# A change to a kernel

A Trainium2 kernel in Tile for eight cores. Each change is traced through the code before it is run; then its result is given, and at the end why.

## The inputs

From the reference program:

~~~python
D_MODEL = 1024
BATCH = 1
SEQ = 512
DEPTH = 1
HGRN_HEADS = 4
HGRN_HEAD_DIM = 128
HGRN_WIDTH = HGRN_HEADS * HGRN_HEAD_DIM
HGRN_CHUNK = 64
FOX_HEADS = 8
FOX_HEAD_DIM = 64
FOX_WIDTH = FOX_HEADS * FOX_HEAD_DIM
FOX_QBLOCK = 128
PEER_HEADS = 8
PEER_DK = 256
PEER_DK_HALF = PEER_DK // 2
N_KEYS = 128
N_EXPERTS = N_KEYS * N_KEYS
PEER_TOPK = 16
PEER_CHUNK = 128
RMS_EPS = 1e-6
_IN_SIZES = (HGRN_WIDTH, HGRN_WIDTH, HGRN_WIDTH, HGRN_WIDTH,
             FOX_WIDTH, FOX_WIDTH, FOX_WIDTH, FOX_HEADS,
             D_MODEL, D_MODEL)
IN_WIDTH = sum(_IN_SIZES)
IN_SPLITS = tuple(int(v) for v in np.cumsum(_IN_SIZES)[:-1])
kernel_name = "hgrn2_fox_gated_peer_block"
_drawn_inputs = setup_float32
def setup_float32(seed: int = 0) -> dict:
    key = jax.random.key(0)
    ks = jax.random.split(key, 16)
    f32 = jnp.float32
    nrm = lambda k, shape, s: jax.random.normal(k, shape, f32) * s
    return {
        "x": nrm(ks[0], (BATCH, SEQ, D_MODEL), 1.0),
        "norm_mix_w": 1.0 + nrm(ks[1], (DEPTH, D_MODEL), 0.02),
        "w_in": nrm(ks[2], (DEPTH, D_MODEL, IN_WIDTH), D_MODEL ** -0.5),
        "hgrn_lb_logits": nrm(ks[3], (DEPTH + 1, HGRN_WIDTH), 0.5),
        "hgrn_norm_w": 1.0 + nrm(ks[4], (DEPTH, HGRN_WIDTH), 0.02),
        "fox_f_bias": 2.0 + nrm(ks[5], (DEPTH, FOX_HEADS), 0.5),
        "w_branch_hgrn": nrm(ks[6], (DEPTH, HGRN_WIDTH, D_MODEL), HGRN_WIDTH ** -0.5),
        "w_branch_fox": nrm(ks[7], (DEPTH, FOX_WIDTH, D_MODEL), FOX_WIDTH ** -0.5),
        "w_out": nrm(ks[8], (DEPTH, D_MODEL, D_MODEL), D_MODEL ** -0.5),
        "norm_ffn_w": 1.0 + nrm(ks[9], (DEPTH, D_MODEL), 0.02),
        "peer_w_q": nrm(ks[10], (DEPTH, D_MODEL, PEER_HEADS * PEER_DK), D_MODEL ** -0.5),
        "peer_sub_keys": nrm(ks[11], (DEPTH, PEER_HEADS, 2, N_KEYS, PEER_DK_HALF), PEER_DK_HALF ** -0.5),
        "peer_u": nrm(ks[12], (DEPTH, N_EXPERTS, D_MODEL), D_MODEL ** -0.5),
        "peer_v": nrm(ks[13], (DEPTH, N_EXPERTS, D_MODEL), 0.5),
        "norm_final_w": 1.0 + nrm(ks[14], (D_MODEL,), 0.02),
    }
def setup_float32(seed=0):
    import zlib
    import numpy as np
    out = dict(_drawn_inputs(seed))
    spreads = {}
    factors = {'hgrn_norm_w': 3.012, 'norm_final_w': 2.874}
    for name, (base, spread) in spreads.items():
        noise = np.random.default_rng([zlib.crc32(name.encode()), seed]).standard_normal(out[name].shape)
        drawn = base * np.exp(spread * noise) if base else spread * noise
        out[name] = __import__('jax').numpy.asarray(drawn.astype(out[name].dtype))
    for name, factor in factors.items():
        out[name] = (out[name] * factor).astype(out[name].dtype)
    return out
def setup_inputs():
    return {k: jnp.asarray(v).astype(jnp.bfloat16) for k, v in setup_float32(0).items()}
~~~

## The kernel

This version passes the check below. Parts that the changes do not touch are left out, as marked.

~~~python
import concourse.bass as bass
from concourse import mybir
from concourse.kernels.custom_comms.mesh import (
    tile_mesh_allgather_device,
    tile_mesh_alltoall_device,
    tile_mesh_einops_device,
    tile_mesh_reducescatter_device,
)
BF = mybir.dt.bfloat16
F32 = mybir.dt.float32
U32 = mybir.dt.uint32
A = mybir.AluOpType
AF = mybir.ActivationFunctionType
AX = mybir.AxisListType
RG = [list(range(8))]
ALL = ("core_a", "core_b", "hbm")
NQ = 4
def input_shard_spec():
    return {
        "hgrn_lb_logits": (None, ("core_a", "core_b")),
        "hgrn_norm_w": (None, ALL),
        "fox_f_bias": (None, ALL),
        "peer_w_q": (None, None, ALL),
        "peer_sub_keys": (None, ALL, None, None, None),
        "peer_u": (None, ALL, None),
        "peer_v": (None, ALL, None),
    }
def kernel(tc, ins, outs):
    nc = tc.nc
    V, S, G, PE, SP = nc.vector, nc.scalar, nc.gpsimd, nc.tensor, nc.sync
    pid = SP.partition_id()
    x = ins["x"]
    def later(inst, before):
        tc.add_manual_dep(inst.ins, before.ins.name, mybir.DependencyInfo(mybir.DependencyClass.NoSync, mybir.DependencyReason.DATA))
        return inst
    def after_dep(inst, before):
        tc.add_manual_dep(inst.ins, before.ins.name, mybir.DependencyInfo(mybir.DependencyClass.Sync, mybir.DependencyReason.DATA))
# ... lines 38 to 41 left out
    ):
        def bank(dt=F32, tag="mx"):
            n = 512 if dt == F32 else 1024
            return ps.tile([128, n], dt, tag=tag, name=tag, bufs={"mx": 4, "ut": 2, "v": 2}[tag])
        ident = keep.tile([128, 128], BF, name="ident")
        G.memset(ident[:], 1.0)
        G.affine_select(ident[:], ident[:], pattern=[[-1, 128]], compare_op=A.is_equal, fill=0.0, base=0, channel_multiplier=1)
        epst = keep.tile([128, 1], F32, name="epst")
        V.memset(epst[:], 1e-6)
        mhalf = keep.tile([128, 4], F32, name="mhalf")
# ... lines 52 to 56 left out
        mp = peer_cm.__enter__()
        xt = [mp.tile([128, 1024], BF, name=f"x{i}", tag=f"x{i}") for i in range(4)]
        wn8 = mp.tile([8, 128], BF, name="wn8")
# ... lines 60 to 63 left out
        wst = mp.tile([128, 8, 712], BF, name="wst")
        wv = mp.tile([128, 8, 192], BF, name="wv")
        def wcols(off, n):
            return w_in[0, :, bass.ds(off, n)].rearrange("(k p) c -> p k c", p=128)
        head = (pid // 2) * 128
        par = (pid % 2) * 64
        SP.dma_start(out=wst[:, :, 200:328], in_=wcols(head + 512, 128))
        SP.dma_start(out=wst[:, :, 328:456], in_=wcols(head, 128))
        SP.dma_start(out=wst[:, :, 0:64], in_=wcols(pid * 64 + 2560, 64))
        SP.dma_start(out=wst[:, :, 64:65], in_=wcols(pid + 3584, 1))
        SP.dma_start(out=wst[:, :, 72:136], in_=wcols(pid * 64 + 2048, 64))
        SP.dma_start(out=wst[:, :, 136:200], in_=wcols(pid * 64 + 1536, 64))
        SP.dma_start(out=wv[:, :, 0:64], in_=wcols(head + 1088 - par, 64))
        SP.dma_start(out=wv[:, :, 64:128], in_=wcols(pid * 64 + 1024, 64))
        SP.dma_start(out=wv[:, :, 128:192], in_=wcols(pid * 64 + 3072, 64))
        SP.dma_start(out=wst[:, :, 456:584], in_=wcols(pid * 128 + 3592, 128))
        SP.dma_start(out=wst[:, :, 584:712], in_=wcols(pid * 128 + 4616, 128))
        lbt = mp.tile([128, 2], BF, name="lbt")
        S.dma_start(out=lbt[:], in_=ins["hgrn_lb_logits"].rearrange("a c -> c a"))
        nwt = mp.tile([128, 1], BF, name="nwt")
        S.dma_start(out=nwt[64:128, :], in_=ins["hgrn_norm_w"].rearrange("a c -> c a"))
        fbt = mp.tile([128, 1], BF, name="fbt")
        S.dma_start(out=fbt[64:65, :], in_=ins["fox_f_bias"][:, :])
        wq = keep.tile([128, 8, 256], BF, name="wq")
        SP.dma_start(out=wq[:], in_=ins["peer_w_q"][0].rearrange("(k p) n -> p k n", p=128))
        keys = keep.tile([128, 2, 128], BF, name="keys")
        SP.dma_start(out=keys[:], in_=ins["peer_sub_keys"][0, 0].rearrange("a n d -> n a d"))
        ut = keep.tile([128, 8, 2048], BF, name="ut")
        us = []
        def load_u(es, behind=None):
            for e in es:
                u = keep.tile([128, 1024], BF, tag="us", name="us", bufs=9)
                d = SP.dma_start(out=u[:], in_=ins["peer_u"][0, 128 * e:128 * e + 128, :])
                if behind is not None:
                    after_dep(d, behind)
                us.append(u)
        load_u(range(4))
        wab = mp.tile([128, 8, 1024], BF, name="wab")
        SP.dma_start(out=wab[0:64], in_=ins["w_branch_fox"][0].rearrange("(s p) n -> p s n", p=64))
        SP.dma_start(out=wab[64:128], in_=ins["w_branch_hgrn"][0].rearrange("(s p) n -> p s n", p=64))
        wout = mp.tile([128, 8, 1024], BF, name="wout")
        SP.dma_start(out=wout[:], in_=ins["w_out"][0].rearrange("(k p) n -> p k n", p=128))
        xown = mp.tile([128, 512], BF, name="xown")
        wfb = mp.tile([128, 512], BF, name="wfb")
        for hh in range(2):
            for q in range(NQ):
                SP.dma_start(out=xown[64 * hh + q:64 * hh + 64:4, :], in_=x[0, bass.ds(pid * 64 + 16 * q, 16), 512 * hh:512 * hh + 512])
            SP.dma_start(out=wfb[64 * hh:64 * hh + 64, :], in_=ins["norm_ffn_w"][0:1, 512 * hh:512 * hh + 512].partition_broadcast(64))
        load_u(range(4, 9))
        ones = mp.tile([128, 512], BF, name="ones")
        V.memset(ones[:], 1.0)
        pwarm = bank(F32, "v")
        def keep_warm(n):
            for _ in range(n):
                PE.matmul(pwarm[:], lhsT=ones[:, 0:128], rhs=ones[:], start=True, stop=True)
        keep_warm(7)
        xT = mp.tile([128, 8, 512], BF, name="xT")
        ssq = mp.tile([128, 4], F32, name="ssq")
        rst = mp.tile([128, 4], F32, name="rst")
        junk = mp.tile([128, 1024], BF, name="junk")
        identf = mp.tile([128, 128], F32, name="identf")
        fmask = mp.tile([128, 128], BF, name="fmask")
        V.memset(fmask[:], 0.0)
        hmask = mp.tile([128, 128], F32, name="hmask")
        V.memset(hmask[:], 0.0)
        for j in range(4):
            V.memset(hmask[32 * j:32 * j + 32, 32 * j:32 * j + 32], 1.0)
        V.tensor_copy(identf[:], ident[:])
        ident2 = mp.tile([128, 128], BF, name="ident2")
        V.tensor_scalar(ident2[:], ident[:], 2.0, None, op0=A.mult)
        onef = mp.tile([128, 128], F32, name="onef")
        V.memset(onef[:], 1.0)
        pwn = bank(BF, "ut")
        PE.transpose(pwn[:, 0:8], wn8[:], ident[0:8, 0:8])
        wcol = mp.tile([128, 8], BF, name="wcol")
        V.tensor_copy(wcol[:], pwn[:, 0:8])
        pts = []
        for i in range(4):
            S.activation(junk[:], xt[i][:], AF.Square, accum_out=ssq[:, i:i + 1])
            pt = bank(BF)
            for k in range(8):
                PE.transpose(pt[:, 128 * k:128 * k + 128], xt[i][:, 128 * k:128 * k + 128], ident[:])
            keep_warm(1)
            V.tensor_tensor(xT[:, :, 128 * i:128 * i + 128], pt[:].rearrange("p (k t) -> p k t", k=8), wcol[:].unsqueeze(2).to_broadcast([128, 8, 128]), op=A.mult)
        pair = mp.tile([128, 128], F32, name="pair")
        G.tensor_copy(pair[:, 0:64], identf[:, 0:64])
        G.tensor_copy(pair[:, 64:128], identf[:, 64:128])
        G.tensor_copy(pair[64:128, 0:64], identf[64:128, 64:128])
        G.tensor_copy(pair[0:64, 64:128], identf[0:64, 0:64])
        for j in range(4):
            r = slice(32 * j, 32 * j + 32)
            G.affine_select(hmask[r, r], hmask[r, r], pattern=[[1, 32]], compare_op=A.is_ge, fill=0.0, base=0, channel_multiplier=-1)
        G.affine_select(fmask[:], fmask[:], pattern=[[-1, 128]], compare_op=A.is_ge, fill=1e30, base=0, channel_multiplier=1)
        stb = mp.tile([128, 4, 128], BF, name="stb")
        def proj(lo, n, parts=1, tag="mx", behind=None):
            p = bank(F32, tag)
            w = 512 // parts
            for c in range(0, 512, w):
                for k in range(8):
                    mm = PE.matmul(p[0:n, c:c + w], lhsT=wst[:, k, lo:lo + n], rhs=xT[:, k, c:c + w], start=(k == 0), stop=(k == 7))
                    if behind is not None and c + k == 0:
                        later(mm, behind)
            return p
        pf = proj(200, 128, parts=2)
        pq = bank()
        for k in range(4):
            PE.matmul(pq[:], lhsT=wst[:, k, 328:456], rhs=xT[:, k, :], start=(k == 0), stop=False)
        prb = bank(F32, "ut")
        dg = mp.tile([128, 4, 128], F32, name="dg", tag="thf")
        V.tensor_scalar(rst[:], ssq[:], 1.0 / 1024, 1e-6, op0=A.mult, op1=A.add)
        G.tensor_tensor(rst[:], rst[:], mhalf[:], op=A.pow)
        for i in range(4):
            V.tensor_scalar(dg[:, i, :], identf[:], rst[:, i:i + 1], None, op0=A.mult)
            PE.matmul(prb[:, 128 * i:128 * i + 128], lhsT=onef[:], rhs=dg[:, i, :], start=True, stop=True)
        rbc = mp.tile([128, 512], F32, name="rbc")
        S.copy(rbc[:], prb[:])
        for k in range(4, 8):
            PE.matmul(pq[:], lhsT=wst[:, k, 328:456], rhs=xT[:, k, :], start=False, stop=(k == 7))
        lb = mp.tile([128, 4], F32, name="lb")
        V.tensor_tensor(lb[:, 0:1], lbt[:, 0:1], lbt[:, 1:2], op=A.subtract)
        S.activation(lb[:, 1:2], lb[:, 0:1], AF.Tanh, scale=0.5)
        V.tensor_scalar(lb[:, 2:3], lb[:, 1:2], 0.25, 0.75, op0=A.mult, op1=A.add)
        V.tensor_scalar(lb[:, 3:4], lb[:, 1:2], -0.25, 0.25, op0=A.mult, op1=A.add)
        lbA, lbB = lb[:, 2:3], lb[:, 3:4]
        nfb = mp.tile([128, 1], F32, name="nfb")
        V.tensor_scalar(nfb[64:65, :], fbt[64:65, :], -1.0, None, op0=A.mult)
        nlbB = mp.tile([128, 1], F32, name="nlbB")
        V.tensor_scalar(nlbB[:], lbB, -1.0, None, op0=A.mult)
        man.__exit__(None, None, None)
        def perm(ap):
            return ap.rearrange("p (s q t) -> p s q t", s=8, q=4)
        def rs(out, p, lo=0, hi=128, **kw):
            return V.tensor_tensor(out, p[lo:hi, :], rbc[lo:hi, :], op=A.mult)
        thf = mp.tile([128, 512], F32, name="thf", tag="thf")
        rs(thf[:], pf)
        S.activation(thf[:], thf[:], AF.Tanh, scale=0.5)
        sqz = mp.tile([128, 512], F32, name="sqz", tag="sc", bufs=2)
        rs(sqz[:], pq)
        sq = mp.tile([128, 512], BF, name="sq")
        last_silu = S.activation(sq[:], sqz[:], AF.Silu)
        kk = mp.tile([128, 512], BF, name="kk")
        G.tensor_scalar(kk[:], thf[:], nlbB[:], lbB, op0=A.mult, op1=A.add)
        exp_set = later(S.preload_act_table_set("natural_log_exp_and_others"), last_silu)
        lf = mp.tile([128, 512], F32, name="lf", tag="x0")
        i0 = S.activation(lf[:], thf[:], AF.Ln, bias=lbA, scale=lbB)
        later(i0, exp_set)
        L = mp.tile([128, 16, 32], F32, name="L", tag="x1")
        Lscan = V.tensor_tensor_scan(L[:].rearrange("p c t -> p (c t)"), ones[:], lf[:], 0.0, op0=A.mult, op1=A.add)
        Lr = mp.tile([128, 16, 32], F32, name="Lr", tag="x2")
        V.tensor_tensor(Lr[:], L[:], L[:, :, 15:16].to_broadcast([128, 16, 32]), op=A.subtract)
        Lr2 = Lr[:].rearrange("p c t -> p (c t)")
        eq = mp.tile([128, 512], BF, name="eq")
        S.activation(eq[:], Lr2, AF.Exp)
        ek = mp.tile([128, 512], BF, name="ek")
        S.activation(ek[:], Lr2, AF.Exp, scale=-1.0)
        qd = mp.tile([128, 512], BF, name="qd")
        V.tensor_tensor(qd[:], sq[:], eq[:], op=A.mult)
        kd = mp.tile([128, 512], BF, name="kd")
        V.tensor_tensor(kd[:], kk[:], ek[:], op=A.mult)
        Fc = mp.tile([128, 15], F32, name="Fc")
        V.tensor_tensor(Fc[:].unsqueeze(2), L[:, 1:16, 15:16], L[:, 0:15, 15:16], op=A.subtract)
        S.activation(Fc[:], Fc[:], AF.Exp)
        qs = mp.tile([128, 15, 32], BF, name="qs")
        G.tensor_tensor(qs[:], qd[:, 32:512].rearrange("p (c t) -> p c t", c=15), Fc[:].unsqueeze(2).to_broadcast([128, 15, 32]), op=A.mult)
        pk = proj(0, 65)
        zf = mp.tile([128, 2, 512], F32, name="zf")
        z = zf[64:65]
        rs(z[:, 0, :], pk, 64, 65)
        S.activation(z[:, 1, :], z[:, 0, :], AF.Abs, bias=fbt[64:65, :])
        S.activation(z[:, 0, :], z[:, 0, :], AF.Relu, bias=nfb[64:65, :], scale=-1.0)
        fk = mp.tile([64, 512], BF, name="fk")
        rs(fk[:], pk, 0, 64)
        pqg = proj(72, 128)
        fq = mp.tile([64, 512], BF, name="fq")
        later(V.scalar_tensor_tensor(fq[:], pqg[0:64, :], -0.125, rbc[0:64, :], op0=A.mult, op1=A.mult), Lscan)
        gz = mp.tile([128, 512], F32, name="gz")
        V.tensor_tensor(gz[64:128].rearrange("p (s t q) -> p s q t", s=8, q=4), perm(pqg[64:128, :]), perm(rbc[64:128, :]), op=A.mult)
        i1 = S.activation(z[:, 1, :], z[:, 1, :], AF.Exp, scale=-1.0)
        later(i1, exp_set)
        S.activation(z[:, 1, :], z[:, 1, :], AF.Ln, bias=1.0)
        V.tensor_tensor(z[:, 0, :], z[:, 0, :], z[:, 1, :], op=A.add)
        V.tensor_tensor_scan(z[:, 1, :], ones[64:65, :], z[:, 0, :], 0.0, op0=A.mult, op1=A.subtract)
        va = mp.tile([128, 4, 192], BF, name="va")
        vh, vf = va[:, :, 0:128], va[:, :, 128:192]
        for i2 in range(2):
            pv = bank()
            for i in (2 * i2, 2 * i2 + 1):
                o = 192 * (i % 2)
                for k in range(8):
                    PE.matmul(pv[:, o:o + 192], lhsT=xT[:, k, 128 * i:128 * i + 128], rhs=wv[:, k, :], start=(k == 0), stop=(k == 7))
            for i in (2 * i2, 2 * i2 + 1):
                o = 192 * (i % 2)
                S.mul(va[:, i, :], pv[:, o:o + 192], rst[:, i:i + 1])
        ptk = bank(BF)
        for i in range(4):
            PE.transpose(ptk[:, 128 * i:128 * i + 128], kd[:, 128 * i:128 * i + 128], ident[:])
        kdn = mp.tile([128, 512], BF, name="kdn")
        V.tensor_copy(kdn[:], ptk[:, 0:512])
        psc = bank(F32, "ut")
        for i in range(4):
            PE.matmul(psc[:, 128 * i:128 * i + 128], lhsT=kd[:, 128 * i:128 * i + 128], rhs=qd[:, 128 * i:128 * i + 128], start=True, stop=True)
        Q = [None] * 16
        R = [None] * 16
        pkv = [bank() for _ in range(4)]
        for i in range(4):
            for j in range(4):
                r = slice(32 * j, 32 * j + 32)
                kv_end = PE.matmul(pkv[j][:, 128 * i:128 * i + 128], lhsT=kdn[r, 128 * i:128 * i + 128], rhs=vh[r, i, :], start=True, stop=True)
        for i in range(4):
            for j in range(4):
# ... lines 274 to 276 left out
                Q[c] = mp.tile([128, 128], F32, tag="Q", name="Q", bufs=4) if c < 14 else mp.tile([128, 128], BF, name="Q14")
                if c == 0:
                    Q0 = V.tensor_copy(Q[c][:], pkv[0][:, 0:128])
                else:
                    V.scalar_tensor_tensor(Q[c][:], Q[c - 1][:], Fc[:, c - 1:c], pkv[j][:, 128 * i:128 * i + 128], op0=A.mult, op1=A.add)
                R[c] = Q[c]
                if c < 14:
                    R[c] = mp.tile([128, 128], BF, tag="R", name="R", bufs=14)
                    (S.copy if c % 2 else G.tensor_copy)(R[c][:], Q[c][:])
        osq = mp.tile([128, 512], BF, name="osq")
        orr = mp.tile([128, 512], F32, name="orr", tag="thf")
        orp = mp.tile([128, 512], F32, name="orp", tag="x0")
        sg = mp.tile([128, 512], F32, name="sg", tag="x2")
        G.tensor_scalar(sg[64:128, :], gz[64:128, :], -80.0, None, op0=A.max)
        S.activation(sg[64:128, :], sg[64:128, :], AF.Exp, scale=-1.0)
        S.activation(sg[64:128, :], sg[64:128, :], AF.Ln, bias=1.0)
        S.activation(sg[64:128, :], sg[64:128, :], AF.Exp, scale=-1.0)
        G.tensor_tensor(sg[64:128, :], gz[64:128, :], sg[64:128, :], op=A.mult)
        ab = mp.tile([128, 8, 64], BF, name="ab")
        ab4 = ab[:].rearrange("p s (t q) -> p s q t", q=4)
        ot = mp.tile([128, 512], F32, name="ot", tag="x1")
        pcb = bank(F32, "v")
        PE.matmul(pcb[:], lhsT=onef[64:65, :], rhs=z[:, 1, :], start=True, stop=True)
        cb = mp.tile([128, 512], F32, name="cb", tag="x3")
        S.copy(cb[:], pcb[:])
        mxs = mp.tile([128, 16], F32, name="mxs")
        PT = mp.tile([128, 4, 4, 128], BF, name="PT")
        scs = [None] * 4
        def fox_scores(i):
            n = 128 * (i + 1)
            pS = bank(F32, "v")
            PE.matmul(pS[:, 0:n], lhsT=fq[:, 128 * i:n], rhs=fk[:, 0:n], start=True, stop=False)
            PE.matmul(pS[:, n - 128:n], lhsT=ident[:], rhs=fmask[:], start=False, stop=True)
            sc = mp.tile([128, 512], F32, tag="sc", name="sc", bufs=2)
            V.tensor_tensor_reduce(sc[:, 0:n], pS[:, 0:n], cb[:, 0:n], 1.0, 3e38, op0=A.add, op1=A.min, accum_out=mxs[:, i:i + 1])
            scs[i] = sc
        def fox_probs(i):
            n = 128 * (i + 1)
            P = mp.tile([128, 512], BF, tag="P", name="P", bufs=4)
            e = S.activation(P[:, 0:n], scs[i][:, 0:n], AF.Exp, scale=-1.0, bias=mxs[:, i:i + 1], accum_out=mxs[:, 4 + i:5 + i])
            dr = mp.tile([128, 128], BF, tag="dr", name="dr", bufs=2)
            V.reciprocal(mxs[:, 8 + i:9 + i], mxs[:, 4 + i:5 + i])
            V.tensor_scalar(dr[:], ident[:], mxs[:, 8 + i:9 + i], None, op0=A.mult)
            ptp = bank(F32, "ut")
            for j in range(i + 1):
                PE.matmul(ptp[:, 128 * j:128 * j + 128], lhsT=P[:, 128 * j:128 * j + 128], rhs=dr[:], start=True, stop=True)
            (V.tensor_copy if i == 3 else S.copy)(PT[:, 0:i + 1, i, :], ptp[:, 0:n].rearrange("p (j t) -> p j t", t=128))
            return e
        gab = mp.tile([128, 8, 2, 64], BF, name="gab")
        def gate(g):
            pg = proj(456 + 128 * g, 128, tag="ut")
            gc = mp.tile([128, 512], F32, name="gc", tag="gc", bufs=2)
            S.copy(gc[:], pg[:])
            return G.tensor_tensor(gab[:, :, g, :].rearrange("p s (t q) -> p s q t", q=4), perm(gc[:]), perm(rbc[:]), op=A.mult)
# ... lines 331 to 338 left out
        for hh in range(2):
# ... lines 340 to 359 left out
        gr = mp.tile([128, 8, 2, 64], BF, name="gr")
# ... lines 361 to 366 left out
        wqT = keep.tile([128, 2, 1024], BF, name="wqT")
        keyT = keep.tile([128, 2, 128], BF, name="keyT")
        wsc = keep.tile([128, 8, 256], BF, name="wsc")
        def u_tiles(es, on, behind=None, evict_behind=None):
            for e, eng in zip(es, on):
                pu = bank(BF, ("ut", "v")[e % 2])
                for k in range(8):
                    tr = PE.transpose(pu[:, 128 * k:128 * k + 128], us[e][:, 128 * k:128 * k + 128], ident[:])
                    if k == 0 and behind is not None:
                        later(tr, behind)
                pu3 = pu[:].rearrange("p (k n) -> p k n", k=8)
                ev = (V.tensor_copy if eng == "v" else S.copy)(ut[:, :, 128 * e:128 * e + 128], pu3)
                if eng == "s":
                    later(ev, gr_done)
                if evict_behind is not None and evict_behind.ins.engine == ev.ins.engine:
                    later(ev, evict_behind)
        def key_tiles(behind):
            pkT = bank(BF, "ut")
            for p in range(2):
                tr = PE.transpose(pkT[:, 128 * p:128 * p + 128], keys[:, p, :], ident[:])
                if p == 0:
                    later(tr, behind)
            V.tensor_copy(keyT[:].rearrange("p a n -> p (a n)"), pkT[:, 0:256])
            for p in range(2):
                pt = bank(BF, "ut")
                for k in range(8):
                    PE.transpose(pt[:, 128 * k:128 * k + 128], wq[:, k, 128 * p:128 * p + 128], ident[:])
                V.tensor_copy(wqT[:, p, :], pt[:])
        def score_weights(behind, evict_behind):
            for k2 in range(4):
                pw = bank(F32, "ut")
                for kk2 in range(2):
                    k = 2 * k2 + kk2
                    for p in range(2):
                        mm = PE.matmul(pw[:, 256 * kk2 + 128 * p:256 * kk2 + 128 * p + 128], lhsT=wqT[:, p, 128 * k:128 * k + 128], rhs=keyT[:, p, :], start=True, stop=True)
                        if k2 + kk2 + p == 0:
                            later(mm, behind)
                later(S.copy(wsc[:, 2 * k2:2 * k2 + 2, :].rearrange("p k n -> p (k n)"), pw[:]), evict_behind)
        rab = mp.tile([128, 8, 64], BF, name="rab")
        tile_mesh_alltoall_device(tc, rab[:], ab[:], replica_groups=RG)
        gelu_set = later(later(S.preload_act_table_set("gelu_and_others"), ab_done), last_norm)
        gr_done = later(S.activation(gr[:], gr[:], AF.Tanh, scale=0.5), gelu_set)
        u_tiles(range(0, 4), "vvvs", fox_end, ab_last)
        key_tiles(fox_end)
        ph = bank(F32, "v")
        PE.matmul(ph[:], lhsT=ident2[:], rhs=xown[:], start=True, stop=False)
        m1 = mp.tile([128, 8, 64], BF, name="m1")
        m2 = mp.tile([128, 8, 64], BF, name="m2")
        mg = mg0 = None
        for hh in range(2):
            pa, pb = bank(), bank()
            for k in range(4 * hh, 4 * hh + 4):
                o = 64 * (k % 4)
                for s in range(8):
                    PE.matmul(pa[:, o:o + 64], lhsT=wab[64:128, s, 128 * k:128 * k + 128], rhs=rab[64:128, s, :], start=(s == 0), stop=(s == 7))
                    mg0 = mg if k == 0 and s == 1 else mg0
                    mg = PE.matmul(pb[:, o:o + 64], lhsT=wab[0:64, s, 128 * k:128 * k + 128], rhs=rab[0:64, s, :], start=(s == 0), stop=(s == 7))
            ks = slice(4 * hh, 4 * hh + 4)
            V.scalar_tensor_tensor(m1[:, ks, :], gr[:, ks, 0, :], 1.0, pa[:, 0:256].rearrange("p (k t) -> p k t", k=4), op0=A.add, op1=A.mult)
            V.scalar_tensor_tensor(m2[:, ks, :], gr[:, ks, 1, :], 1.0, pb[:, 0:256].rearrange("p (k t) -> p k t", k=4), op0=A.add, op1=A.mult)
            V.tensor_tensor(m1[:, ks, :], m1[:, ks, :], m2[:, ks, :], op=A.add)
        load_u(range(9, 16), mg0)
        h2 = keep.tile([128, 512], F32, name="h2")
        for k in range(8):
            for hh in range(2):
                wo = PE.matmul(ph[64 * hh:64 * hh + 64, :], lhsT=m1[:, k, :], rhs=wout[:, k, 512 * hh:512 * hh + 512], start=False, stop=(k == 7))
        st2 = keep.tile([128, 4], F32, name="st2")
        h2sq = S.activation(junk[:, 0:512], ph[:], AF.Square, scale=0.5, accum_out=st2[:, 0:1])
        u_tiles(range(4, 6), "vs", wo, h2sq)
        pst = bank()
        st_mm = PE.matmul(pst[:, 0:1], lhsT=pair[:], rhs=st2[:, 0:1], start=True, stop=True)
        score_weights(st_mm, h2sq)
        u_tiles(range(6, 8), "vs", st_mm)
        V.tensor_scalar(st2[:, 1:2], pst[:, 0:1], 4.0 / 1024, 4e-6, op0=A.mult, op1=A.add)
        G.tensor_tensor(st2[:, 1:2], st2[:, 1:2], mhalf[:, 0:1], op=A.pow)
        h2d = nc.dram_tensor("h2d", [NQ, 16, 1024], F32)
        h2c = [keep.tile([128, 128], F32, name=f"h2c{q}") for q in range(NQ)]
        xn2 = mp.tile([128, 512], BF, name="xn2")
        V.scalar_tensor_tensor(xn2[:], ph[:], st2[:, 1:2], wfb[:], op0=A.mult, op1=A.mult)
        V.tensor_scalar(h2[:], ph[:], 0.5, None, op0=A.mult)
# ... lines 447 to 449 left out
        x2s = mp.tile([128, 8, 64], BF, name="x2s")
        V.tensor_copy(x2s[:].rearrange("p (h k) t -> p k h t", h=2), pt2[:, 0:512].rearrange("p (k h t) -> p k h t", k=4, h=2))
        x2 = keep.tile([128, 8, 512], BF, name="x2")
        tile_mesh_allgather_device(tc, x2[:].rearrange("p k (r t) -> p k r t", r=8), x2s[:], "R p k t -> S p k R t", replica_groups=RG)
        u_tiles(range(8, 16), "vsvvsvvs", xtr)
        peer_cm.__exit__(None, None, None)
        with tc.sbuf_pool(name="peer", bufs=1, reuse_waits="tile") as pp:
            iot = pp.tile([128, 128, 16], BF, name="iot")
            G.iota(iot[:], pattern=[[1, 128], [0, 16]], base=0, channel_multiplier=0, allow_small_or_imprecise_dtypes=True)
            iob = pp.tile([128, 16], F32, name="iob")
            G.iota(iob[:], pattern=[[1, 16]], base=0, channel_multiplier=0, allow_small_or_imprecise_dtypes=True)
            s0a = pp.tile([128, NQ, 256], F32, name="s0a")
            for q in range(NQ):
                pss2 = bank()
                for k in range(8):
                    mm = PE.matmul(pss2[:, 0:256], lhsT=x2[:, k, q::4], rhs=wsc[:, k, :], start=(k == 0), stop=(k == 7))
                    first_mm = mm if q + k == 0 else first_mm
                S.copy(s0a[:, q, :], pss2[:, 0:256])
            vt = pp.tile([128, 16, 1024], BF, name="vt")
            for q in range(NQ):
                for hh in range(2):
                    d = SP.dma_start(out=h2d[q][:, 512 * hh:512 * hh + 512], in_=h2[64 * hh + q:64 * hh + 64:4, :])
                    after_dep(d, first_mm)
            for q in range(NQ):
                S.dma_start(out=h2c[q][:], in_=h2d[q].rearrange("t (b n) -> (t b) n", b=8))
            cidx = [None] * NQ
            def topk(q):
                s0 = s0a[:, q].rearrange("p (a n) -> p a n", a=2)
                s1 = pp.tile([128, 2, 128], F32, tag="s1", name="s1", bufs=1)
                vv = pp.tile([128, 2, 16], F32, tag="vv", name="vv", bufs=2)
                ix = pp.tile([128, 2, 16], U32, tag="ix", name="ix", bufs=2)
                two = range(2)
                for p in two:
                    V.max(vv[:, p, 0:8], s0[:, p, :])
                for p in two:
                    V.match_replace(s1[:, p, :], vv[:, p, 0:8], s0[:, p, :], -3e38)
                for p in two:
                    V.max(vv[:, p, 8:16], s1[:, p, :])
                for p in two:
                    V.max_index(ix[:, p, 0:8], vv[:, p, 0:8], s0[:, p, :])
                ca = pp.tile([128, 16, 16], F32, tag="ca", name="ca", bufs=1)
                V.tensor_tensor(ca[:], vv[:, 0, :].unsqueeze(2).to_broadcast([128, 16, 16]), vv[:, 1:2, :].to_broadcast([128, 16, 16]), op=A.add)
                for p in two:
                    V.max_index(ix[:, p, 8:16], vv[:, p, 8:16], s1[:, p, :])
                ixf = pp.tile([128, 2, 16], BF, tag="ixf", name="ixf", bufs=2)
                ca2 = ca[:].rearrange("p a b -> p (a b)")
                cb2 = pp.tile([128, 256], F32, tag="cb2", name="cb2", bufs=1)
                tv = pp.tile([128, 16], F32, tag="tv", name="tv", bufs=2)
                ti = pp.tile([128, 16], U32, tag="ti", name="ti", bufs=2)
                gt = pp.tile([128, 3, 16], F32, tag="gt", name="gt", bufs=2)
                gs = pp.tile([128, 2], F32, tag="gs", name="gs", bufs=2)
                V.max(tv[:, 0:8], ca2)
                V.tensor_copy(ixf[:], ix[:])
                V.match_replace(cb2[:], tv[:, 0:8], ca2, -3e38)
                V.max_index(ti[:, 0:8], tv[:, 0:8], ca2)
                V.max(tv[:, 8:16], cb2[:])
                jk = pp.tile([128, 2, 16], U32, tag="jk", name="jk", bufs=2)
                V.max_index(ti[:, 8:16], tv[:, 8:16], cb2[:])
                V.tensor_scalar(gt[:, 0, :], tv[:], tv[:, 0:1], None, op0=A.subtract)
                S.activation(gt[:, 0, :], gt[:, 0, :], AF.Tanh, scale=0.5)
                V.tensor_scalar(jk[:, 0, :], ti[:], 4, None, op0=A.logical_shift_right)
                V.tensor_scalar(jk[:, 1, :], ti[:], 15, None, op0=A.bitwise_and)
                eqt = pp.tile([128, 2, 16, 16], BF, tag="eqt", name="eqt", bufs=1)
                co = pp.tile([128, 3, 16], BF, tag="co", name="co", bufs=2)
                V.tensor_tensor(eqt[:], jk[:].unsqueeze(3).to_broadcast([128, 2, 16, 16]), iob[:].unsqueeze(1).unsqueeze(1).to_broadcast([128, 2, 16, 16]), op=A.is_equal)
                V.tensor_scalar(gt[:, 1, :], gt[:, 0, :], -1.0, 1.0, op0=A.mult, op1=A.add)
                V.tensor_tensor(eqt[:], eqt[:], ixf[:].unsqueeze(2).to_broadcast([128, 2, 16, 16]), op=A.mult)
                V.reciprocal(gt[:, 1, :], gt[:, 1, :])
                with nc.allow_low_precision(reason="exact small integers, one nonzero term each"):
                    V.tensor_reduce(co[:, 0:2, :], eqt[:], axis=AX.X, op=A.add)
                V.scalar_tensor_tensor(gt[:, 2, :], gt[:, 0, :], 1.0, gt[:, 1, :], op0=A.add, op1=A.mult)
                V.tensor_reduce(gs[:, 0:1], gt[:, 2, :], axis=AX.X, op=A.add)
                V.reciprocal(gs[:, 1:2], gs[:, 0:1])
                V.tensor_scalar(co[:, 2, :], gt[:, 2, :], gs[:, 1:2], None, op0=A.mult)
                rc = pp.tile([16, 8, 48], BF, tag="rc", name="rc", bufs=2)
                tile_mesh_einops_device(tc, rc[:], co[:].rearrange("p a b -> p (a b)"), rearrange="R (S i) c -> S i R c", replica_groups=RG, stream="idx")
                cidx[q] = rc
            grt = [None] * NQ
            hot = [None] * NQ
            def gates_a(q):
                rc = cidx[q]
                rt = pp.tile([16, 3, 128], BF, tag="rt", name="rt", bufs=2)
                V.tensor_copy(rt[:].rearrange("p v (r k) -> p r v k", r=8), rc[:].rearrange("p r (v k) -> p r v k", v=3))
                pti = bank(BF, "ut")
                for v in range(3):
                    PE.transpose(pti[:, 16 * v:16 * v + 16], rt[:, v, :], ident[0:16, 0:16])
                it = pp.tile([128, 3, 16], BF, tag="it", name="it", bufs=2)
                V.tensor_copy(it[:].rearrange("p v i -> p (v i)"), pti[:, 0:48])
                oq = pp.tile([128, 128, 16], BF, tag="oq", name="oq", bufs=2)
                op_ = pp.tile([128, 128, 16], BF, tag="op", name="op", bufs=2)
                V.tensor_tensor(oq[:], iot[:], it[:, 1:2, :].to_broadcast([128, 128, 16]), op=A.is_equal)
                V.tensor_tensor(op_[:], iot[:], it[:, 0:1, :].to_broadcast([128, 128, 16]), op=A.is_equal)
                V.tensor_tensor(op_[:], op_[:], it[:, 2:3, :].to_broadcast([128, 128, 16]), op=A.mult)
                hot[q] = (oq, op_)
            def gates_b(q):
                oq, op_ = hot[q]
                gsd = pp.tile([128, 8, 16, 16], BF, tag="gsd", name="gsd", bufs=2)
                for t4 in range(4):
                    pg = bank(F32, "ut")
                    for t in range(4):
                        i = 4 * t4 + t
                        PE.matmul(pg[:, 128 * t:128 * t + 128], lhsT=oq[:, :, i], rhs=op_[:, :, i], start=True, stop=True)
                    S.copy(gsd[:, :, :, 4 * t4:4 * t4 + 4].rearrange("p s a t -> p (s a) t"), pg[:].rearrange("p (t e) -> p e t", t=4))
                gq = pp.tile([128, 8, 256], BF, tag="gq", name="gq", bufs=NQ)
                tile_mesh_alltoall_device(tc, gq[:], gsd[:].rearrange("p s a t -> p s (a t)"), replica_groups=RG, stream="g")
                grt[q] = gq
            at = pp.tile([128, 16, 4, 128], BF, name="at", tag="at")
            last_mm = [None]
            def upart(es):
                for e in es:
                    pu = bank()
                    for k in range(8):
                        mm = PE.matmul(pu[:], lhsT=ut[:, k, 128 * e:128 * e + 128], rhs=x2[:, k, :], start=(k == 0), stop=(k == 7))
                    if e < 8:
                        d = SP.dma_start(out=vt[:, 2 * e:2 * e + 2, :], in_=ins["peer_v"][0, 256 * e:256 * e + 256, :].rearrange("(a p) d -> p a d", p=128))
                        after_dep(d, first_mm if e == 0 else last_mm[0])
                    last_mm[0] = mm
                    S.activation(at[:, e].rearrange("p q m -> p m q"), pu[:].rearrange("p (m q) -> p m q", q=4), AF.Gelu)
            wts = [None] * NQ
            def weigh(q, hh):
                if hh == 0:
                    wts[q] = pp.tile([128, 16, 8, 16], BF, tag="wt", name="wt", bufs=2)
                es = slice(8 * hh, 8 * hh + 8)
                V.tensor_tensor(wts[q][:, es], at[:, es, q, :].rearrange("p a (r t) -> p a r t", r=8), grt[q][:].rearrange("p r (a t) -> p a r t", a=16)[:, es], op=A.mult)
            def vhalf(q, ys, hh, mid=None, at_e=8):
                wt = wts[q]
                py = bank(F32, "v")
                for e in range(16):
                    if e == at_e and mid is not None:
                        mid()
                    PE.matmul(py[:], lhsT=wt[:, e].rearrange("p r t -> p (r t)"), rhs=vt[:, e, 512 * hh:512 * hh + 512], start=(e == 0), stop=(e == 15))
                (S.copy if hh == 0 else V.tensor_copy)(ys[:, 512 * hh:512 * hh + 512], py[:])
            def vsend(q, ys):
                yr = pp.tile([128, 128], BF, tag="yr", name="yr", bufs=2)
                tile_mesh_reducescatter_device(tc, yr[:], ys[:], "R (S t) (b n) -> S (t b) n", {"b": 8}, replica_groups=RG)
                return yr
            def finish(q, yr):
                V.tensor_tensor(h2c[q][:], h2c[q][:], yr[:], op=A.add)
                jk2 = pp.tile([128, 128], BF, tag="jk2", name="jk2", bufs=2)
                st3 = pp.tile([128, 3], F32, tag="st3", name="st3", bufs=2)
                S.activation(jk2[:], h2c[q][:], AF.Square, accum_out=st3[:, 0:1])
                prs = bank()
                PE.matmul(prs[:, 0:1], lhsT=blk[:].rearrange("p g j -> p (g j)"), rhs=st3[:, 0:1], start=True, stop=True)
                V.tensor_scalar(st3[:, 1:2], prs[:, 0:1], 1.0 / 1024, 1e-6, op0=A.mult, op1=A.add)
                G.tensor_tensor(st3[:, 2:3], st3[:, 1:2], mhalf[:, 0:1], op=A.pow)
                yo = pp.tile([128, 128], BF, tag="yo", name="yo", bufs=2)
                V.scalar_tensor_tensor(yo[:], h2c[q][:], st3[:, 2:3], wlb[:], op0=A.mult, op1=A.mult)
                ya = ut[0:16, 4 * (q % 2):4 * (q % 2) + 4, :].rearrange("p k n -> p (k n)").rearrange("p (r d) -> p r d", r=8)
                tile_mesh_allgather_device(tc, ya, yo[:], "R (t b) n -> S t R (b n)", {"b": 8}, replica_groups=RG, stream="ag")
                SP.dma_start(out=outs[0][0].rearrange("(r q t) d -> q t r d", r=8, q=4)[q], in_=ya)
            blk = pp.tile([128, 16, 8], F32, name="blk")
            G.memset(blk[:], 1.0)
            G.affine_select(blk[:], blk[:], pattern=[[-8, 16], [0, 8]], compare_op=A.is_ge, fill=0.0, base=0, channel_multiplier=1)
            G.affine_select(blk[:], blk[:], pattern=[[8, 16], [0, 8]], compare_op=A.is_ge, fill=0.0, base=7, channel_multiplier=-1)
            man = tc.manual_schedule(engines={V.engine})
            man.__enter__()
            yst = [pp.tile([128, 1024], BF, tag="ys", name="ys", bufs=2) for _ in range(2)] * 2
# ... lines 607 to 617 left out
            gates_b(1)
            weigh(0, 0)
            topk(3)
            wlb = pp.tile([128, 128], BF, name="wlb")
            for t in range(16):
                d = SP.dma_start(out=wlb[8 * t:8 * t + 8, :], in_=ins["norm_final_w"].rearrange("(b n) -> b n", b=8))
                after_dep(d, last_mm[0])
            upart(range(13, 16))
            weigh(0, 1)
            gates_a(2)
            vhalf(0, yst[0], 0)
            weigh(1, 0)
            weigh(1, 1)
            gates_b(2)
            gates_a(3)
            vhalf(0, yst[0], 1)
            y0 = vsend(0, yst[0])
            gates_b(3)
            vhalf(1, yst[1], 0)
            weigh(2, 0)
            weigh(2, 1)
            vhalf(1, yst[1], 1)
            y1 = vsend(1, yst[1])
# ... lines 641 to 643 left out
            vhalf(2, yst[2], 0, mid=lambda: finish(0, y0))
            weigh(3, 0)
            weigh(3, 1)
            vhalf(2, yst[2], 1, mid=lambda: finish(1, y1))
            y2 = vsend(2, yst[2])
# ... lines 649 to 654 left out
~~~

## The check

Each version is built for the chip and then run in the instruction-level simulator with its race detector on. The run must end, and the outputs must be finite and agree with the reference within bounds. A version can fail by a data race, a semaphore race, a deadlock, NaN or inf, wrong values, a read of memory that it has not written, or a refusal by the build. The simulator fills memory that was never written with NaN and refuses most reads of bytes that still belong to an earlier tile. Tile gives a tile its slot at its first write; tiles of one tag take their slots in the order in which the code first writes them, while other ready work may be reordered; a deadlock over slots is found when the kernel is built.

## Change 1, to the kernel above

~~~diff
--- before.py
+++ after.py
@@ -140,6 +140,9 @@
         pts = []
         for i in range(4):
             S.activation(junk[:], xt[i][:], AF.Square, accum_out=ssq[:, i:i + 1])
+            if i == 3:
+                V.tensor_scalar(rst[:], ssq[:], 1.0 / 1024, 1e-6, op0=A.mult, op1=A.add)
+                G.tensor_tensor(rst[:], rst[:], mhalf[:], op=A.pow)
             pt = bank(BF)
             for k in range(8):
                 PE.transpose(pt[:, 128 * k:128 * k + 128], xt[i][:, 128 * k:128 * k + 128], ident[:])
@@ -165,20 +168,12 @@
                         later(mm, behind)
             return p
         pf = proj(200, 128, parts=2)
-        pq = bank()
-        for k in range(4):
-            PE.matmul(pq[:], lhsT=wst[:, k, 328:456], rhs=xT[:, k, :], start=(k == 0), stop=False)
         prb = bank(F32, "ut")
-        dg = mp.tile([128, 4, 128], F32, name="dg", tag="thf")
-        V.tensor_scalar(rst[:], ssq[:], 1.0 / 1024, 1e-6, op0=A.mult, op1=A.add)
-        G.tensor_tensor(rst[:], rst[:], mhalf[:], op=A.pow)
         for i in range(4):
-            V.tensor_scalar(dg[:, i, :], identf[:], rst[:, i:i + 1], None, op0=A.mult)
-            PE.matmul(prb[:, 128 * i:128 * i + 128], lhsT=onef[:], rhs=dg[:, i, :], start=True, stop=True)
+            PE.matmul(prb[:, 128 * i:128 * i + 128], lhsT=rst[:, i:i + 1].to_broadcast([128, 128]), rhs=identf[:], start=True, stop=True)
         rbc = mp.tile([128, 512], F32, name="rbc")
         S.copy(rbc[:], prb[:])
-        for k in range(4, 8):
-            PE.matmul(pq[:], lhsT=wst[:, k, 328:456], rhs=xT[:, k, :], start=False, stop=(k == 7))
+        pq = proj(328, 128)
         lb = mp.tile([128, 4], F32, name="lb")
         V.tensor_tensor(lb[:, 0:1], lbt[:, 0:1], lbt[:, 1:2], op=A.subtract)
         S.activation(lb[:, 1:2], lb[:, 0:1], AF.Tanh, scale=0.5)
@@ -196,14 +191,10 @@
             return V.tensor_tensor(out, p[lo:hi, :], rbc[lo:hi, :], op=A.mult)
         thf = mp.tile([128, 512], F32, name="thf", tag="thf")
         rs(thf[:], pf)
-        S.activation(thf[:], thf[:], AF.Tanh, scale=0.5)
-        sqz = mp.tile([128, 512], F32, name="sqz", tag="sc", bufs=2)
-        rs(sqz[:], pq)
-        sq = mp.tile([128, 512], BF, name="sq")
-        last_silu = S.activation(sq[:], sqz[:], AF.Silu)
+        last_tanh = S.activation(thf[:], thf[:], AF.Tanh, scale=0.5)
         kk = mp.tile([128, 512], BF, name="kk")
         G.tensor_scalar(kk[:], thf[:], nlbB[:], lbB, op0=A.mult, op1=A.add)
-        exp_set = later(S.preload_act_table_set("natural_log_exp_and_others"), last_silu)
+        exp_set = later(S.preload_act_table_set("natural_log_exp_and_others"), last_tanh)
         lf = mp.tile([128, 512], F32, name="lf", tag="x0")
         i0 = S.activation(lf[:], thf[:], AF.Ln, bias=lbA, scale=lbB)
         later(i0, exp_set)
@@ -212,14 +203,20 @@
         Lr = mp.tile([128, 16, 32], F32, name="Lr", tag="x2")
         V.tensor_tensor(Lr[:], L[:], L[:, :, 15:16].to_broadcast([128, 16, 32]), op=A.subtract)
         Lr2 = Lr[:].rearrange("p c t -> p (c t)")
-        eq = mp.tile([128, 512], BF, name="eq")
-        S.activation(eq[:], Lr2, AF.Exp)
         ek = mp.tile([128, 512], BF, name="ek")
         S.activation(ek[:], Lr2, AF.Exp, scale=-1.0)
-        qd = mp.tile([128, 512], BF, name="qd")
-        V.tensor_tensor(qd[:], sq[:], eq[:], op=A.mult)
         kd = mp.tile([128, 512], BF, name="kd")
         V.tensor_tensor(kd[:], kk[:], ek[:], op=A.mult)
+        zq = mp.tile([128, 512], F32, name="zq", tag="sc", bufs=2)
+        rs(zq[:], pq)
+        eq = mp.tile([128, 512], F32, name="eq")
+        V.tensor_scalar(eq[:], zq[:], -80.0, None, op0=A.max)
+        later(S.activation(eq[:], eq[:], AF.Exp, scale=-1.0), exp_set)
+        S.activation(eq[:], eq[:], AF.Ln, bias=1.0)
+        V.tensor_tensor(eq[:], Lr2, eq[:], op=A.subtract)
+        S.activation(eq[:], eq[:], AF.Exp)
+        qd = mp.tile([128, 512], BF, name="qd")
+        V.tensor_tensor(qd[:], zq[:], eq[:], op=A.mult)
         Fc = mp.tile([128, 15], F32, name="Fc")
         V.tensor_tensor(Fc[:].unsqueeze(2), L[:, 1:16, 15:16], L[:, 0:15, 15:16], op=A.subtract)
         S.activation(Fc[:], Fc[:], AF.Exp)
@@ -233,16 +230,6 @@
         S.activation(z[:, 0, :], z[:, 0, :], AF.Relu, bias=nfb[64:65, :], scale=-1.0)
         fk = mp.tile([64, 512], BF, name="fk")
         rs(fk[:], pk, 0, 64)
-        pqg = proj(72, 128)
-        fq = mp.tile([64, 512], BF, name="fq")
-        later(V.scalar_tensor_tensor(fq[:], pqg[0:64, :], -0.125, rbc[0:64, :], op0=A.mult, op1=A.mult), Lscan)
-        gz = mp.tile([128, 512], F32, name="gz")
-        V.tensor_tensor(gz[64:128].rearrange("p (s t q) -> p s q t", s=8, q=4), perm(pqg[64:128, :]), perm(rbc[64:128, :]), op=A.mult)
-        i1 = S.activation(z[:, 1, :], z[:, 1, :], AF.Exp, scale=-1.0)
-        later(i1, exp_set)
-        S.activation(z[:, 1, :], z[:, 1, :], AF.Ln, bias=1.0)
-        V.tensor_tensor(z[:, 0, :], z[:, 0, :], z[:, 1, :], op=A.add)
-        V.tensor_tensor_scan(z[:, 1, :], ones[64:65, :], z[:, 0, :], 0.0, op0=A.mult, op1=A.subtract)
         va = mp.tile([128, 4, 192], BF, name="va")
         vh, vf = va[:, :, 0:128], va[:, :, 128:192]
         for i2 in range(2):
@@ -254,6 +241,16 @@
             for i in (2 * i2, 2 * i2 + 1):
                 o = 192 * (i % 2)
                 S.mul(va[:, i, :], pv[:, o:o + 192], rst[:, i:i + 1])
+        pqg = proj(72, 128)
+        fq = mp.tile([64, 512], BF, name="fq")
+        later(V.scalar_tensor_tensor(fq[:], pqg[0:64, :], -0.125, rbc[0:64, :], op0=A.mult, op1=A.mult), Lscan)
+        gz = mp.tile([128, 512], F32, name="gz")
+        V.tensor_tensor(gz[64:128].rearrange("p (s t q) -> p s q t", s=8, q=4), perm(pqg[64:128, :]), perm(rbc[64:128, :]), op=A.mult)
+        i1 = S.activation(z[:, 1, :], z[:, 1, :], AF.Exp, scale=-1.0)
+        later(i1, exp_set)
+        S.activation(z[:, 1, :], z[:, 1, :], AF.Ln, bias=1.0)
+        V.tensor_tensor(z[:, 0, :], z[:, 0, :], z[:, 1, :], op=A.add)
+        V.tensor_tensor_scan(z[:, 1, :], ones[64:65, :], z[:, 0, :], 0.0, op0=A.mult, op1=A.subtract)
         ptk = bank(BF)
         for i in range(4):
             PE.transpose(ptk[:, 128 * i:128 * i + 128], kd[:, 128 * i:128 * i + 128], ident[:])
@@ -407,7 +404,6 @@
         gelu_set = later(later(S.preload_act_table_set("gelu_and_others"), ab_done), last_norm)
         gr_done = later(S.activation(gr[:], gr[:], AF.Tanh, scale=0.5), gelu_set)
         u_tiles(range(0, 4), "vvvs", fox_end, ab_last)
-        key_tiles(fox_end)
         ph = bank(F32, "v")
         PE.matmul(ph[:], lhsT=ident2[:], rhs=xown[:], start=True, stop=False)
         m1 = mp.tile([128, 8, 64], BF, name="m1")
@@ -435,12 +431,13 @@
         u_tiles(range(4, 6), "vs", wo, h2sq)
         pst = bank()
         st_mm = PE.matmul(pst[:, 0:1], lhsT=pair[:], rhs=st2[:, 0:1], start=True, stop=True)
+        key_tiles(wo)
         score_weights(st_mm, h2sq)
         u_tiles(range(6, 8), "vs", st_mm)
         V.tensor_scalar(st2[:, 1:2], pst[:, 0:1], 4.0 / 1024, 4e-6, op0=A.mult, op1=A.add)
         G.tensor_tensor(st2[:, 1:2], st2[:, 1:2], mhalf[:, 0:1], op=A.pow)
         h2d = nc.dram_tensor("h2d", [NQ, 16, 1024], F32)
-        h2c = [keep.tile([128, 128], F32, name=f"h2c{q}") for q in range(NQ)]
+        h2c = [keep.tile([64, 256], F32, name=f"h2c{q}") for q in range(NQ)]
         xn2 = mp.tile([128, 512], BF, name="xn2")
         V.scalar_tensor_tensor(xn2[:], ph[:], st2[:, 1:2], wfb[:], op0=A.mult, op1=A.mult)
         V.tensor_scalar(h2[:], ph[:], 0.5, None, op0=A.mult)
@@ -471,7 +468,7 @@
                     d = SP.dma_start(out=h2d[q][:, 512 * hh:512 * hh + 512], in_=h2[64 * hh + q:64 * hh + 64:4, :])
                     after_dep(d, first_mm)
             for q in range(NQ):
-                S.dma_start(out=h2c[q][:], in_=h2d[q].rearrange("t (b n) -> (t b) n", b=8))
+                S.dma_start(out=h2c[q][:], in_=h2d[q].rearrange("t (b n) -> (t b) n", b=4))
             cidx = [None] * NQ
             def topk(q):
                 s0 = s0a[:, q].rearrange("p (a n) -> p a n", a=2)
@@ -578,29 +575,33 @@
                     if e == at_e and mid is not None:
                         mid()
                     PE.matmul(py[:], lhsT=wt[:, e].rearrange("p r t -> p (r t)"), rhs=vt[:, e, 512 * hh:512 * hh + 512], start=(e == 0), stop=(e == 15))
-                (S.copy if hh == 0 else V.tensor_copy)(ys[:, 512 * hh:512 * hh + 512], py[:])
+                if q < 3 or hh == 0:
+                    S.copy(ys[:, 512 * hh:512 * hh + 512], py[:])
+                else:
+                    S.copy(ys[:, 512:704], py[:, 0:192])
+                    V.tensor_copy(ys[:, 704:1024], py[:, 192:512])
             def vsend(q, ys):
-                yr = pp.tile([128, 128], BF, tag="yr", name="yr", bufs=2)
-                tile_mesh_reducescatter_device(tc, yr[:], ys[:], "R (S t) (b n) -> S (t b) n", {"b": 8}, replica_groups=RG)
+                yr = pp.tile([64, 256], BF, tag="yr", name="yr", bufs=2)
+                tile_mesh_reducescatter_device(tc, yr[:], ys[:], "R (S t) (b n) -> S (t b) n", {"b": 4}, replica_groups=RG)
                 return yr
             def finish(q, yr):
                 V.tensor_tensor(h2c[q][:], h2c[q][:], yr[:], op=A.add)
-                jk2 = pp.tile([128, 128], BF, tag="jk2", name="jk2", bufs=2)
-                st3 = pp.tile([128, 3], F32, tag="st3", name="st3", bufs=2)
+                jk2 = pp.tile([64, 256], BF, tag="jk2", name="jk2", bufs=2)
+                st3 = pp.tile([64, 3], F32, tag="st3", name="st3", bufs=2)
                 S.activation(jk2[:], h2c[q][:], AF.Square, accum_out=st3[:, 0:1])
                 prs = bank()
-                PE.matmul(prs[:, 0:1], lhsT=blk[:].rearrange("p g j -> p (g j)"), rhs=st3[:, 0:1], start=True, stop=True)
-                V.tensor_scalar(st3[:, 1:2], prs[:, 0:1], 1.0 / 1024, 1e-6, op0=A.mult, op1=A.add)
-                G.tensor_tensor(st3[:, 2:3], st3[:, 1:2], mhalf[:, 0:1], op=A.pow)
-                yo = pp.tile([128, 128], BF, tag="yo", name="yo", bufs=2)
+                PE.matmul(prs[0:64, 0:1], lhsT=blk[:].rearrange("p g j -> p (g j)"), rhs=st3[:, 0:1], start=True, stop=True)
+                V.tensor_scalar(st3[:, 1:2], prs[0:64, 0:1], 1.0 / 1024, 1e-6, op0=A.mult, op1=A.add)
+                G.tensor_tensor(st3[:, 2:3], st3[:, 1:2], mhalf[0:64, 0:1], op=A.pow)
+                yo = pp.tile([64, 256], BF, tag="yo", name="yo", bufs=2)
                 V.scalar_tensor_tensor(yo[:], h2c[q][:], st3[:, 2:3], wlb[:], op0=A.mult, op1=A.mult)
                 ya = ut[0:16, 4 * (q % 2):4 * (q % 2) + 4, :].rearrange("p k n -> p (k n)").rearrange("p (r d) -> p r d", r=8)
-                tile_mesh_allgather_device(tc, ya, yo[:], "R (t b) n -> S t R (b n)", {"b": 8}, replica_groups=RG, stream="ag")
+                tile_mesh_allgather_device(tc, ya, yo[:], "R (t b) n -> S t R (b n)", {"b": 4}, replica_groups=RG, stream="ag")
                 SP.dma_start(out=outs[0][0].rearrange("(r q t) d -> q t r d", r=8, q=4)[q], in_=ya)
-            blk = pp.tile([128, 16, 8], F32, name="blk")
+            blk = pp.tile([64, 16, 4], F32, name="blk")
             G.memset(blk[:], 1.0)
-            G.affine_select(blk[:], blk[:], pattern=[[-8, 16], [0, 8]], compare_op=A.is_ge, fill=0.0, base=0, channel_multiplier=1)
-            G.affine_select(blk[:], blk[:], pattern=[[8, 16], [0, 8]], compare_op=A.is_ge, fill=0.0, base=7, channel_multiplier=-1)
+            G.affine_select(blk[:], blk[:], pattern=[[-4, 16], [0, 4]], compare_op=A.is_ge, fill=0.0, base=0, channel_multiplier=1)
+            G.affine_select(blk[:], blk[:], pattern=[[4, 16], [0, 4]], compare_op=A.is_ge, fill=0.0, base=3, channel_multiplier=-1)
             man = tc.manual_schedule(engines={V.engine})
             man.__enter__()
             yst = [pp.tile([128, 1024], BF, tag="ys", name="ys", bufs=2) for _ in range(2)] * 2
@@ -618,16 +619,16 @@
             gates_b(1)
             weigh(0, 0)
             topk(3)
-            wlb = pp.tile([128, 128], BF, name="wlb")
+            wlb = pp.tile([64, 256], BF, name="wlb")
             for t in range(16):
-                d = SP.dma_start(out=wlb[8 * t:8 * t + 8, :], in_=ins["norm_final_w"].rearrange("(b n) -> b n", b=8))
+                d = SP.dma_start(out=wlb[4 * t:4 * t + 4, :], in_=ins["norm_final_w"].rearrange("(b n) -> b n", b=4))
                 after_dep(d, last_mm[0])
             upart(range(13, 16))
             weigh(0, 1)
+            weigh(1, 0)
+            weigh(1, 1)
             gates_a(2)
             vhalf(0, yst[0], 0)
-            weigh(1, 0)
-            weigh(1, 1)
             gates_b(2)
             gates_a(3)
             vhalf(0, yst[0], 1)
~~~

### Trace

1. The diff, hunk by hunk.
 - `rst` scale and pow move into the `i == 3` trip, before the last transposes.
 - `dg` (tag `thf`) goes. `prb` (tag `ut`) is filled with `lhsT=rst[:, i:i + 1].to_broadcast([128, 128])`. The split `pq` becomes `proj(328, 128)` (tag `mx`).
 - Silu, `sq` and `sqz` go; `exp_set` is hung on `last_tanh`.
 - `zq` (tag `sc`) and an F32 `eq` compute the silu through Exp and Ln.
 - `pqg`, `fq`, `gz` and the `z` chain move below the `va` loop.
 - `key_tiles` moves below `st_mm`, behind `wo`.
 - `h2c`, `yr`, `jk2`, `st3`, `yo`, `blk` and `wlb` go from 128 rows to 64 rows; b goes 8 to 4.
 - `vhalf` evicts on S, except that `q == 3, hh == 1` is split between S and V.
 - Both `weigh(1, ...)` calls move before `gates_a(2)`.

2. Are all four `ssq` columns written when `rst` is read? Trip 0 writes column 0, trip 1 column 1, and trip 3 writes column 3 by `S.activation(... accum_out=ssq[:, i:i + 1])` before the new `V.tensor_scalar(rst[:], ssq[:], ...)`. V then does xT trip 2, `rst`, xT trip 3. The `S.activation` that writes `ssq` does not wait for xT trip 3, so a fixed V order makes no cycle. The pow on G follows by a tracked dependency. The filling of `mhalf` is in omitted lines 52 to 56; the old pow read it too, only later, and it was traced earlier in either case.

3. Does the new `prb` hold the right values? Entry [m, n] = sum over k of rst[k, i] * identf[k, n] = rst[n, i], on every row m. The old product was onef times diag(rst), the same number. `identf` is written by `V.tensor_copy(identf[:], ident[:])` before the transpose loop. Both operands are fp32 in SBUF, 128 partitions, 128 columns. A step of 0 lies in dim 1, not dim 0, so the Trainium skill's SBUF rule that partitions come from dim 0 alone is met. Four `start=True` writes to disjoint columns of one bank: each is a complete group, so the clearing of written-bits costs nothing. `onef` stays for `pcb`.

4. Can the `mx` banks block? First writes now run pf, pq, pk, pv, pv', pqg, ptk on four slots. If the banks are released in that order, pv' waits for `rs(thf[:], pf)`, which needs only `rbc`; pqg waits for `rs(zq[:], pq)`, which needs pq and `rbc`; ptk takes pk's slot, freed by the two `rs` reads of pk. None of these readers needs a later bank, so the chain runs forward.

5. Is the silu algebra equal? `eq` = exp(-max(zq, -80)), at most e^80, about 5.5e34, finite in fp32. Then ln(1 + eq), then Lr minus that, then exp: exp(Lr) * sigmoid(zq). Times `zq` gives silu(zq) * exp(Lr), the old `sq * eq`. For zq = 0, ln 2 is subtracted and the factor is one half. In the algebra, for zq below -80 the clamp leaves a factor of about e^-80 and the product is negligible. The in-place V subtraction reads and writes the same elements at one start, with two inputs, so no offset overlap.

6. Who else holds the changed tags? `zq` takes one of two `sc` slots until `qd`; the later `fox_scores` tiles follow behind it, and `qd` does not need them. `Lr` (tag `x2`) has a new late reader, and `sg` shares that tag: its first write `G.tensor_scalar(sg[64:128, :], ...)` is later in the code and waits for release. `thf` loses its earlier tenant only. `exp_set` follows `last_tanh`; the first Ln and Exp follow `exp_set`, and nothing before `last_tanh` needs it.

7. Is the moved `z` chain still in order? `z[:, 1, :]` is written by Abs before, read by `i1` after, and `fq` is hung on `Lscan`, which depends only on `lf` and `ones`. `pcb` and the fox functions read later. Closed.

8. Does `key_tiles` still precede its reader? `key_tiles(wo)` writes `keyT` and `wqT`, and the next line `score_weights(st_mm, h2sq)` is their first reader. The `ut` sequence from there is u4, pkT, two wq banks, four pw banks, u6, each evicted at once by V or S. `ph` pins one `v` slot; u5 and u7 alternate on the other. The S evictions hang on `h2sq`, which reads `ph` after `wo`. No reverse edge appears.

9. Do the 64-row shapes agree? ys is 128 by 1024: S = 8, t = 16, b = 4, n = 256, giving row t*4 + b. `h2d[q]` with b=4 gives the same row. `wlb` loop: t = 0 fills rows 0 to 3, t = 7 rows 28 to 31, t = 15 rows 60 to 63, each 256 wide. `blk` keeps p - 4g >= 0 and 3 + 4g - p >= 0: p = 0 gives g = 0, p = 31 gives g = 7, p = 63 gives g = 15. The matmul is K = 64, M = 64 and writes `prs[0:64, 0:1]`; reads stop at row 64. Four row sums over 256 cover 1024. The gather "(t b) n" rebuilds 1024.

10. Does the split eviction collide? `py[:, 0:192]` on S and `py[:, 192:512]` on V are one bank; the PSUM page of the Trainium skill counts read against read as a collision. Both are reads of one tile, and Tile serialises two engines on one bank of a tensor. Columns 512 to 704 and 704 to 1024 cover the half, 192 + 320 = 512. The `q = 3` calls are in omitted lines 649 to 654.

11. Can the fixed V order now hang at `weigh(1, 0)`? It needs `grt[1]`, set by `gates_b(1)`, and `at` from `upart(range(13, 16))`, both written above. `wt` has two slots, for q = 0 and 1, so it need not wait for `vhalf(0)`. `weigh(2, 0)` waits for wts[0], freed by `vhalf(0, yst[0], 1)`, whose eviction is on S. Every core has the same order, and the all-to-all of q = 1 needs no V work after `weigh(1, 0)`.

12. Space, bytes per partition. `keep` grows 2048: from 77152 to 79200 (ut 32768, us 18432, x2 8192, wq, wqT, wsc 12288, h2 2048, h2c 4096, rest 1376). `mp`: eq +1024, sq -1024, net 0; its printed tiles come to about 129248, total about 208448 against about 212,800. Some 4.3 KiB remain, less tiles in omitted lines. With `pp` in its place: about 123700 + 79200 = 202900. Printed lines fit; what helpers take is not shown.

13. Forecast: no fault follows from the printed lines. The riskiest new access is the S and V reading of one `py` bank, closed by Tile's same-bank ordering; the thin space margin and the step-0 stationary operand are what remain. A pass is expected.

Verdict before the run: it passes the check (chance of passing: 82 in 100).

### Result

The version passed the check.

## Why change 1 passed

A near version read memory that it had not written, or went out of bounds:

~~~text
concourse.bass_interp.WorkerFailure: Worker process crashed during simulation: 1 (exit code 1), 2 (exit code 1), 3 (exit code 1), 4 (exit code 1), 5 (exit code 1), 6 (exit code 1), 7 (exit code 1), 8 (exit code 1)
Worker 1 raised RuntimeError: Attempt to read data for sbuf tensor ssq_195 (id: 37) accessed memory that's partially uninitialized
(The other workers' errors are in this exception's `raised`, and on stderr.)
~~~

From that version to this one:

~~~diff
--- before.py
+++ after.py
@@ -140,8 +140,8 @@
         pts = []
         for i in range(4):
+            S.activation(junk[:], xt[i][:], AF.Square, accum_out=ssq[:, i:i + 1])
             if i == 3:
                 V.tensor_scalar(rst[:], ssq[:], 1.0 / 1024, 1e-6, op0=A.mult, op1=A.add)
                 G.tensor_tensor(rst[:], rst[:], mhalf[:], op=A.pow)
-            S.activation(junk[:], xt[i][:], AF.Square, accum_out=ssq[:, i:i + 1])
             pt = bank(BF)
             for k in range(8):
~~~

The place most easily broken is the moved scale of `rst`. `V.tensor_scalar(rst[:], ssq[:], 1.0 / 1024, 1e-6, ...)` reads all four columns of `ssq`, and each column is written by one trip of the loop through `accum_out=ssq[:, i:i + 1]`. Column 3 comes from the trip `i == 3` itself, the same trip that now holds the read.

In the passing version the `S.activation(junk[:], xt[i][:], AF.Square, ...)` line stands above `if i == 3:`, so column 3 has a writer earlier in the code, and Tile derives the wait of V on S from that.

In the near version the same activation stands below the `if`. At the read, only columns 0 to 2 have been written; the write of column 3 comes later in the code, so Tile orders it after the read instead of before it. All eight workers crash, and the one whose error is shown, worker 1, reports `ssq_195` as "partially uninitialized", which fits three columns written out of four. The message names the tensor, not the instruction, but this scale is the only reader of `ssq` in the printed code, and the place of the activation is all that differs between the two versions.

The rule, from the code and the message: Tile takes dependencies in the order the code writes, so a read of a whole tile by V must stand in the code after a write of every part of it. In the kernel before the change the scale stood after the whole loop, which protected it.

On a chip. No chip run of this version is shown, and a pass in the simulator leaves that open.

The trace in hindsight. The forecast was right. Step 2 decided it: it named the trip that writes column 3 and placed the activation before the new read, exactly the line the near version moves. Step 8 counts the `ut` banks rightly, but its "The S evictions hang on `h2sq`" is too wide: `u_tiles(range(6, 8), "vs", st_mm)` passes no `evict_behind`, so the S eviction of u7 is hung on `gr_done` only. Step 11 is false where it says that `weigh(1, 0)` needs `at` from `upart(range(13, 16))`: with `hh == 0` it reads entries 0 to 7 of `at`, and only `weigh(1, 1)` reads 13 to 15. Both calls stand below that `upart`, so the conclusion of step 11 holds. The run settles the doubt left in step 12: the build found room. It also settles for the simulator the step-0 stationary operand of step 3. Steps 2 and 10 leaned on left-out lines for the filling of `mhalf` and the `q = 3` calls, and said so.

To carry over. When a read of a whole tile is moved into the loop that fills it column by column, check that in the last trip the write of the last column stands above the read in the code.
